# A change to a kernel

A Trainium2 kernel in Tile. Each change is traced through the code before it is run; then its result is given, and at the end why.

## The inputs

From the reference program:

~~~python
D_MODEL = 1024
BATCH = 1
SEQ = 1024
DEPTH = 2
N_A_LAYERS = DEPTH // 2
N_B_LAYERS = DEPTH - N_A_LAYERS
MLA_HEADS = 8
QK_NOPE = 128
QK_ROPE = 64
V_HEAD = 128
Q_LORA = 512
KV_LORA = 256
ROPE_THETA = 10000.0
DIFF_HEADS = 8
DIFF_HEAD = 64
DIFF_V = 2 * DIFF_HEAD
LAMBDA_STD = 0.1
D_FF = ((8 * D_MODEL // 3 + 255) // 256) * 256
EPS = 1e-6
Q_BLOCK = 128
NEG_INF = -1e30
kernel_name = "yoco_mla_diffattn_alibi_swiglu"
_drawn_inputs = setup_inputs
def setup_inputs(seed: int = 0) -> dict:
    key = jax.random.key(seed)
    ks = jax.random.split(key, 32)
    def w(k, shape, fan_in):
        return jax.random.normal(k, shape, jnp.float32) * (fan_in ** -0.5)
    def gain(k, shape):
        return 1.0 + 0.02 * jax.random.normal(k, shape, jnp.float32)
    nA, nB = N_A_LAYERS, N_B_LAYERS
    return {
        "x": jax.random.normal(ks[0], (BATCH, SEQ, D_MODEL), jnp.float32),
        "positions": jnp.broadcast_to(jnp.arange(SEQ, dtype=jnp.int32)[None, :], (BATCH, SEQ)),
        "attn_norm": gain(ks[1], (DEPTH, D_MODEL)),
        "ffn_norm": gain(ks[2], (DEPTH, D_MODEL)),
        "final_norm": gain(ks[3], (D_MODEL,)),
        "mla_w_dq": w(ks[4], (nA, D_MODEL, Q_LORA), D_MODEL),
        "mla_q_norm": gain(ks[5], (nA, Q_LORA)),
        "mla_w_uq": w(ks[6], (nA, Q_LORA, MLA_HEADS * (QK_NOPE + QK_ROPE)), Q_LORA),
        "mla_w_dkv": w(ks[7], (nA, D_MODEL, KV_LORA + QK_ROPE), D_MODEL),
        "mla_kv_norm": gain(ks[8], (nA, KV_LORA)),
        "mla_w_ukv": w(ks[9], (nA, KV_LORA, MLA_HEADS * (QK_NOPE + V_HEAD)), KV_LORA),
        "mla_w_o": w(ks[10], (nA, MLA_HEADS * V_HEAD, D_MODEL), MLA_HEADS * V_HEAD),
        "diff_kv_norm": gain(ks[11], (D_MODEL,)),
        "diff_w_k": w(ks[12], (D_MODEL, DIFF_HEADS * 2 * DIFF_HEAD), D_MODEL),
        "diff_w_v": w(ks[13], (D_MODEL, DIFF_HEADS * DIFF_V), D_MODEL),
        "diff_w_q": w(ks[14], (nB, D_MODEL, DIFF_HEADS * 2 * DIFF_HEAD), D_MODEL),
        "diff_lambda_q1": LAMBDA_STD * jax.random.normal(ks[15], (nB, DIFF_HEAD), jnp.float32),
        "diff_lambda_k1": LAMBDA_STD * jax.random.normal(ks[16], (nB, DIFF_HEAD), jnp.float32),
        "diff_lambda_q2": LAMBDA_STD * jax.random.normal(ks[17], (nB, DIFF_HEAD), jnp.float32),
        "diff_lambda_k2": LAMBDA_STD * jax.random.normal(ks[18], (nB, DIFF_HEAD), jnp.float32),
        "diff_subln": gain(ks[19], (nB, DIFF_V)),
        "diff_w_o": w(ks[20], (nB, DIFF_HEADS * DIFF_V, D_MODEL), DIFF_HEADS * DIFF_V),
        "ffn_w_gate_up": w(ks[21], (DEPTH, D_MODEL, 2 * D_FF), D_MODEL),
        "ffn_w_down": w(ks[22], (DEPTH, D_FF, D_MODEL), D_FF),
    }
def setup_inputs(seed=0):
    import zlib
    import numpy as np
    out = dict(_drawn_inputs(seed))
    spreads = {}
    factors = {'attn_norm': 4.331,
     'final_norm': 8.993,
     'mla_q_norm': 8.0,
     'mla_kv_norm': 8.0,
     'diff_kv_norm': 3.66,
     'diff_lambda_k2': 3.642,
     'diff_subln': 39.089,
     'ffn_norm': 8.0,
     'diff_lambda_q1': 3.07,
     'diff_lambda_k1': 4.261}
    for name, (base, spread) in spreads.items():
        noise = np.random.default_rng([zlib.crc32(name.encode()), seed]).standard_normal(out[name].shape)
        drawn = base * np.exp(spread * noise) if base else spread * noise
        out[name] = __import__('jax').numpy.asarray(drawn.astype(out[name].dtype))
    for name, factor in factors.items():
        out[name] = (out[name] * factor).astype(out[name].dtype)
    return out
~~~

## The kernel

This version passes the check below. Parts that the changes do not touch are left out, as marked.

~~~python
from contextlib import ExitStack
from itertools import chain
import numpy as np
import concourse.bass as bass
import concourse.tile as tile
from concourse import mybir
from concourse.masks import make_identity
from concourse._compat import with_exitstack
F32 = mybir.dt.float32
F32R = mybir.dt.float32r
I32 = mybir.dt.int32
AF = mybir.ActivationFunctionType
ALU = mybir.AluOpType
AX = mybir.AxisListType
PSUM = bass.MemoryType.PSUM
DRAM = bass.MemoryType.DRAM
P = 128
D = 1024
# ... lines 19 to 53 left out
        part = (rest // unit) * unit
        out.append(float(part))
        rest -= part
        grid -= 7
    return out
class Lazy:
    def __init__(self, tile_, ap):
        self.tile, self.ap = tile_, ap
    def __getitem__(self, key):
        return Lazy(self.tile, self.ap[key])
    @property
    def shape(self):
        return self.ap.shape
    def rearrange(self, *a, **k):
        return Lazy(self.tile, self.ap.rearrange(*a, **k))
    def bitcast(self, dtype):
        return Lazy(self.tile, self.ap.bitcast(dtype))
    def to_broadcast(self, shape):
        return Lazy(self.tile, self.ap.to_broadcast(shape))
    def unsqueeze(self, axis):
        return Lazy(self.tile, self.ap.unsqueeze(axis))
    def settle(self):
        t = self.tile
        if t.real is None:
            t.real = t.place.tile(t.shape, t.dtype, t.name)
        base = t.real if t.dtype == self.ap.dtype else t.real.bitcast(self.ap.dtype)
        return bass.AP(base.tensor, self.ap.offset, self.ap.ap)
class Held:
    def __init__(self, ring, kind, shape=None, dtype=None, name=None):
        self.ring, self.kind, self.shape, self.dtype, self.name = ring, kind, shape, dtype, name
        self.place, self.real, self.left, self.end = None, None, 0, 0.0
class Place:
    def __init__(self, pool, tag):
        self.pool, self.tag, self.last = pool, tag, None
    def tile(self, shape, dtype, name):
        self.last = self.pool.real.tile(shape, dtype, name=name, tag=self.tag, bufs=1)
        return self.last
class Pool:
    def __init__(self, plan, real, bufs, space):
        self.plan, self.real, self.bufs, self.space = plan, real, bufs, space
        self.places, self.turn, self.rings = {}, {}, {}
    def tile(self, shape, dtype, name, tag=None, bufs=None):
        if self.space == DRAM or tag is None:
            return self.real.tile(shape, dtype, name=name)
        places = self.tag(tag, bufs)
        if not self.plan.on:
            i = self.turn[tag] = (self.turn.get(tag, -1) + 1) % len(places)
            return places[i].tile(shape, dtype, name)
        made, ring = self.rings.get(tag, (None, None))
        if made is not self.plan.log:
            ring = Ring(self.plan, places)
            self.rings[tag] = self.plan.log, ring
        return self.plan.ask(ring, shape, dtype, name)
    def borrow(self, tag, places):
        self.tag(tag).extend(places)
    def tag(self, tag, bufs=None):
        if tag not in self.places:
            self.places[tag] = [Place(self, f"{tag}.{i}") for i in range(bufs or self.bufs)]
        return self.places[tag]
class Ring:
    def __init__(self, plan, places, most=None):
        self.n, self.most = len(places), most or {}
        self.waiting, self.held, self.places, self.psum = {}, {"before": 0}, [], places[0].pool.space == PSUM
        for p in places:
            plan.hold(self, p)
    def free_at(self, t):
        k = t.kind
        first = self.waiting[k][: len(self.places)]
        if t not in first or self.held[k] + first.index(t) >= self.most.get(k, 99):
            return None
        kept = sum(1 for q, w in self.waiting.items() if q != k and w and not self.held[q])
        if len(self.places) - first.index(t) <= (kept if self.n > 1 else 0):
            return None
        return min(at for at, _ in self.places)
    def take(self, t):
        i = min(range(len(self.places)), key=lambda i: self.places[i][0])
        t.place = self.places.pop(i)[1]
        self.waiting[t.kind].remove(t)
        self.held[t.kind] += 1
    def give(self, t):
# ... lines 134 to 143 stand in the diff
        for e in self.ENGINES:
            setattr(self, e, _Engine(self, e))
    def start(self, dram):
        self.on, self.ops, self.log, self.direct, self.rank, self.stream, self.dram = True, [], {}, {}, 0, "main", dram
    def hold(self, ring, place):
        t = Held(ring, "before")
        if place.last is not None:
            t = self.direct.setdefault(place.last.tensor.name, t)
        else:
            self.direct[id(place)] = t
        t.ring, t.place = ring, place
        ring.held["before"] += 1
    def ask(self, ring, shape, dtype, name, kind=None):
        kind = kind or self.stream
        t = Held(ring, kind, shape, dtype, name)
        ring.waiting.setdefault(kind, []).append(t)
        ring.held.setdefault(kind, 0)
        key = (tuple(shape), dtype)
        if key not in self.shapes:
            self.shapes[key] = self.dram.real.tile(shape, dtype, name="shape")
        return Lazy(t, self.shapes[key])
    @staticmethod
    def region(ap, on_chip):
        size = mybir.dt.size(ap.dtype)
        dims = list(ap.ap)
        if not on_chip:
            return (0, 1, ap.offset * size, (ap.offset + sum((n - 1) * s for s, n in dims) + 1) * size)
        row = mybir.dt.size(ap.tensor.dtype)
        for n in ap.tensor.shape[1:]:
            row *= n
        p, f = divmod(ap.offset * size, row)
        return (p, p + dims[0][1], f, f + (sum((n - 1) * s for s, n in dims[1:]) + 1) * size)
    def record(self, engine, name, args, kw):
        op = Op()
        op.engine, op.n, op.rank = engine, len(self.ops), self.rank
        op.after, op.before, op.tiles, op.ready = set(), [], [], 0.0
        old = lambda a: a.settle() if isinstance(a, Lazy) and a.tile.real is not None else a
        args, kw = [old(a) for a in args], {k: old(a) for k, a in kw.items()}
        aps = [a for a in chain(args, kw.values()) if isinstance(a, (Lazy, bass.AP))]
        outs = [a for k, a in kw.items() if k in ("out", "accum_out")]
        if "out" not in kw:
            outs.insert(0, args[0])
        if name == "tensor_tensor_reduce":
            outs.append(args[-1])
        for a in aps:
            writes = any(a is o for o in outs)
            if isinstance(a, Lazy):
                t = key = a.tile
                r = self.region(a.ap, True)
            else:
                key = a.tensor.name
                r = self.region(a, a.space != DRAM)
                t = None if a.space == DRAM else self.direct.setdefault(key, Held(None, "before"))
            if t is not None and t not in op.tiles:
                op.tiles.append(t)
                t.left += 1
            keep = []
            for e in self.log.setdefault(key, []):
                q, w, other = e
                meet = q[0] < r[1] and r[0] < q[1] and q[2] < r[3] and r[2] < q[3]
                if meet and (w or writes) and other is not op:
                    op.after.add(other)
                if not (writes and r[0] <= q[0] and q[1] <= r[1] and r[2] <= q[2] and q[3] <= r[3] and other is not op):
                    keep.append(e)
            keep.append((r, writes, op))
            self.log[key] = keep
        shape = lambda a: a.ap if isinstance(a, Lazy) else a
        n = 1
        for s in outs[0].shape[1:]:
# ... lines 213 to 219 stand in the diff
        op.call = call
# ... lines 221 to 243 stand in the diff
        while len(order) < len(self.ops):
            best = None
# ... lines 246 to 252 stand in the diff
                            at = None if f is None or at is None else max(at, f)
                    if at is not None:
                        mine.append((at, op))
                if mine:
                    first = min(at for at, _ in mine)
                    at, op = min((c for c in mine if c[0] <= first + 1e-6), key=lambda c: (c[1].rank, c[1].n))
                    if best is None or at < best[0]:
                        best = at, op
# ... lines 261 to 267 stand in the diff
                t.left -= 1
                t.end = max(t.end, end + op.late)
                if t.left == 0 and t.ring is not None:
                    t.ring.give(t)
            for o in op.before:
                o.ready = max(o.ready, end + (op.late if o.engine != op.engine or op.engine == "sync" else self.SELF[op.engine]))
                left[o] -= 1
                if not left[o]:
                    ready[o.engine].append(o)
            order.append(op)
        self.on = False
        with self.tc.manual_schedule():
            for op in order:
                op.call()
class _Engine:
    def __init__(self, plan, name):
        self._plan, self._name = plan, name
    def __getattr__(self, name):
        plan, engine = self._plan, self._name
        if plan.on:
            return lambda *args, **kw: plan.record(engine, name, args, kw)
        put = lambda a: a.settle() if isinstance(a, Lazy) else a
        real = getattr(getattr(plan.nc, engine), name)
        return lambda *args, **kw: real(*map(put, args), **{k: put(a) for k, a in kw.items()})
@with_exitstack
def trunk(ctx: ExitStack, tc: tile.TileContext, A: dict):
    nc = Plan(tc)
    def pool(name, bufs=1, stack=ctx, **kw):
        return Pool(nc, stack.enter_context(tc.tile_pool(name=name, bufs=bufs, **kw)), bufs, kw.get("space"))
    const = pool("const")
    dram = pool("dram", space=DRAM)
    mm = pool("mm", 3, space=PSUM)
    ident = const.tile([P, P], F32, name="ident")
    make_identity(tc.nc, ident)
    ones = const.tile([P, 64], F32, name="ones")
    nc.vector.memset(ones, 1.0)
    gains = const.tile([P, N_GAIN], F32, name="gains")
    warm = const.tile([P, 1], F32, name="warm")
    nc.scalar.activation(warm, ones[:, 0:1], AF.Square)
    def gain(which, k):
        c = GAINS[which] + k
        return gains[:, c : c + 1]
    rt = dict(reuse_waits="tile")
    o_hi = dram.tile([HEADS, P, S], F32R, name="o_hi")
    o_lo = dram.tile([HEADS, P, S], F32R, name="o_lo")
    h_spill = dram.tile([2, KT, P, HF], F32, name="h_spill")
    h_mid = dram.tile([2, KT, P, HF], F32, name="h_mid")
    banks = [None, {}]
    def bank(name="ps"):
        if nc.on:
            return nc.ask(banks[0], [P, HF], F32, name, banks[1].get(name))
        return mm.tile([P, HF], F32, name=name, tag="mm")
    def f32(ap):
        return ap.bitcast(F32)
    def move(dst, src):
        nc.sync.dma_start(out=f32(dst), in_=f32(src))
    def split(dst_hi, dst_lo, src, scale=1.0, sub=None):
        nc.scalar.activation(dst_hi, src, AF.Copy, scale=scale)
        if isinstance(scale, float) and scale == 1.0:
            (sub or nc.vector).tensor_tensor(dst_lo, src, f32(dst_hi), ALU.subtract)
        else:
            nc.vector.scalar_tensor_tensor(dst_lo, src, scale, f32(dst_hi), ALU.mult, ALU.subtract)
    def mm3(ps, parts):
        n = len(parts)
        for i, (lh, ll, rh, rl) in enumerate(parts):
            nc.tensor.matmul(ps, lhsT=lh, rhs=rh, start=i == 0, stop=False)
            nc.tensor.matmul(ps, lhsT=lh, rhs=rl, start=False, stop=False)
            nc.tensor.matmul(ps, lhsT=ll, rhs=rh, start=False, stop=i == n - 1)
    small = pool("small", 2)
    def rsqrt(v, w):
        y, z, t = (small.tile([P, w], F32, name=n, tag=f"{n}{w}") for n in ("rsy", "rsz", "rst"))
        nc.vector.tensor_scalar(y.bitcast(I32), v.bitcast(I32), -0.5, 1597463007.0, ALU.mult, ALU.add)
        nc.vector.tensor_tensor(z, y, y, ALU.mult)
        nc.vector.tensor_tensor(z, z, v, ALU.mult)
        nc.vector.tensor_scalar(t, z, 0.375, -1.25, ALU.mult, ALU.add)
        nc.vector.tensor_tensor(t, t, z, ALU.mult)
        nc.vector.scalar_tensor_tensor(y, t, 1.875, y, ALU.add, ALU.mult)
        nc.vector.tensor_tensor(z, y, y, ALU.mult)
        nc.vector.tensor_tensor(z, z, v, ALU.mult)
        nc.vector.tensor_scalar(z, z, -0.5, 1.5, ALU.mult, ALU.add)
# ... lines 348 to 350 left out
    z1 = pool("z1", **rt)
    def in_xa(i, s):
        return s >= 2 or i == 0
    class Tags:
        def __init__(self, where, **names):
            self.where, self.names, self.turn = where, names, {}
        def tile(self, shape, dtype, name, tag, bufs=None):
            places = self.names[tag]
            i = self.turn[tag] = self.turn.get(tag, -1) + 1
            place = places[i % len(places)]
            return self.where(place).tile(shape, dtype, name=name, tag=place, **({"bufs": 1} if place[0] == "h" else {}))
# ... lines 362 to 367 left out
    class Norm:
# ... lines 369 to 371 left out
        def add(self, src, adder=None):
            if self.ss is None:
                self.ss = self.tmp.tile([P, HF], F32, name="ss", tag="ss", bufs=2)[:, : self.width]
                nc.scalar.activation(self.ss, src, AF.Square)
            else:
                sq = self.tmp.tile([P, HF], F32, name="sq", tag=self.tag)[:, : self.width]
                nc.scalar.activation(sq, src, AF.Square)
# ... lines 379 to 382 left out
        def invert(self):
# ... lines 384 to 389 left out
            if self.eps is None:
# ... lines 391 to 415 left out
    with tc.using_default_side("right"):
        late = pool("late", stack=l0)
    krh = late.tile([P, S], F32R, name="krh")
    krl = late.tile([P, S], F32R, name="krl")
    mask = late.tile([P, S], F32, name="mask")
# ... lines 421 to 429 left out
    mm2 = pool("mm2a", 3, stack=right, space=PSUM)
    mm2.borrow("mm2", mm.tag("mx", 1))
    spare = [f"x{i}{s}" for i in (5, 6) for s in (2, 3)]
    tmpa = Tags(lambda q: {"ss": norma, "r": norma, "craw": crawp, "t": norma}.get(q) or (wa_p if q[0] == "w" else early(q)), kraw=("z5",), ss=("ss",), r=("r",), craw=("craw",),
                t=("z6", "z7", "z8", "z9", "t", "t"), xh=[q + "h" for q in spare], xl=[q + "l" for q in spare],
                y=[f"wa{part}{k}" for k in range(4, 8) for part in "hl"], rot=[q + part for q in spare for part in "hl"])
    def trig_tables():
# ... lines 437 to 452 left out
        def less(dst, src, k, c):
            nc.vector.scalar_tensor_tensor(dst, k, -c, src, ALU.mult, ALU.add)
        def near(dst, src, c):
            nc.vector.tensor_scalar(dst, src, c, MAGIC, ALU.mult, ALU.add)
# ... lines 457 to 511 left out
            split(wh[:, a:b], wl[:, a:b], raw[:, a:b], sub=nc.vector if k < 2 else nc.gpsimd)
        wa_h.append(wh)
        wa_l.append(wl)
    def norm_bank(name):
        return mm2.tile([P, HF], F32, name=name, tag="norm", bufs=1)
    def compressed(f, acc, r):
        tok = slice(f * HF, (f + 1) * HF)
        kinds = (("q", Q_LORA, 0, NQ, cqh, cql), ("kv", KV_LORA, NQ, NC_, ckh, ckl))
        norms, raws = [], []
        for which, dim, lo_n, n_t, _, _ in kinds:
            norms.append(Norm(tmpa, dim, fast=f == 1, bank=bank if f else norm_bank))
            for n in range(lo_n, lo_n + n_t):
                c = tmpa.tile([P, HF], F32, name="craw", tag="craw", bufs=6)
                nc.vector.tensor_tensor(c, acc[n], r, ALU.mult)
                norms[-1].add(c)
                raws.append(c)
        kraw = tmpa.tile([P, HF], F32, name="kraw", tag="kraw")
        nc.vector.tensor_tensor(kraw, acc[NA - 1], r, ALU.mult)
        for norm in norms:
            yield
            norm.invert()
        for norm, (which, _, lo_n, n_t, dst_h, dst_l) in zip(norms, kinds):
            yield
            rr = norm.spread()
            for n in range(n_t):
                t = tmpa.tile([P, HF], F32, name="cn", tag="t")
                nc.vector.scalar_tensor_tensor(t, raws[lo_n + n], gain(which, n), rr, ALU.mult, ALU.mult)
                split(dst_h[n][f], dst_l[n][f], t)
        m1 = tmpa.tile([P, HF], F32, name="m1", tag="t")
        m2 = tmpa.tile([P, HF], F32, name="m2", tag="t")
        nc.vector.tensor_tensor(m1[0:64], kraw[0:64], cs[0:64, tok], ALU.mult)
        nc.vector.tensor_tensor(m2[0:64], kraw[64:128], cs[64:128, tok], ALU.mult)
        nc.vector.tensor_tensor(m1[0:64], m1[0:64], m2[0:64], ALU.add)
        split(krh[0:64, tok], krl[0:64, tok], m1[0:64])
        for t in (krh, krl):
            move(t[64:128, tok], t[0:64, tok])
        yield
    def rotary(g, f, ws):
        tok = slice(f * HF, (f + 1) * HF)
        px = []
        for wh, wl in ws:
            ps = mm2.tile([P, HF], F32, name="psr", tag="mm2")
            mm3(ps, [(wh[:, k * P : (k + 1) * P], wl[:, k * P : (k + 1) * P], cqh[k][f], cql[k][f]) for k in range(NQ)])
            px.append(ps)
        for i, (sgn, a, b) in enumerate(((ALU.subtract, c4, s4), (ALU.add, s4, c4))):
            t1 = tmpa.tile([P, HF], F32, name="t1", tag="rot")
            t2 = tmpa.tile([P, HF], F32, name="t2", tag="rot")
            nc.vector.tensor_tensor(t1, px[0], a[:, tok], ALU.mult)
            nc.vector.tensor_tensor(t2, px[1], b[:, tok], ALU.mult)
            nc.gpsimd.tensor_tensor(t1, t1, t2, sgn)
            yh = tmpa.tile([P, HF], F32R, name="yh", tag="y")
            yl = tmpa.tile([P, HF], F32R, name="yl", tag="y")
            split(yh, yl, t1)
            for part, y in ((i, yh), (2 + i, yl)):
                move(qr_d[part, 4 * g : 4 * g + 4, :, tok].rearrange("h f t -> (h f) t"), y)
    def rotary_weights(g):
        ws = []
        for i in range(2):
            raw = wa_p.tile([P, NQ * P], F32, name="wrr", tag="war", bufs=3)
            nc.sync.dma_start(out=raw, in_=A["wuqr"][2 * g + i])
            wh = wa_p.tile([P, NQ * P], F32R, name="wrh", tag=f"wah{2 * g + i}")
            wl = wa_p.tile([P, NQ * P], F32R, name="wrl", tag=f"wal{2 * g + i}")
            split(wh, wl, raw)
            ws.append((wh, wl))
        return ws
    TRIG = (0, 6)
    LEAD, INV, STEP = 4, (5, 6), {(1, 2), (1, 3), (1, 4), (1, 5), (1, 6)}
    before = iter(())
    w0 = Tags(early, raw=("z0", "z1"), hi=("z2", "z3"), lo=("z4", "z5"), khi=("z6", "z7"), klo=("z8", "z9"))
    def weight(src, width, k=""):
        raw = w0.tile([P, HF], F32, "wraw", "raw")[:, :width]
        nc.sync.dma_start(out=raw, in_=src)
        wh = w0.tile([P, HF], F32R, "whi", k + "hi")[:, :width]
        wl = w0.tile([P, HF], F32R, "wlo", k + "lo")[:, :width]
        split(wh, wl, raw, sub=nc.gpsimd)
        return wh, wl
    heads = {}
    def project_early():
        st = heads[0] = {}
        st["wq"] = weight(A["wuqn"][0], NQ * P)
# ... lines 592 to 597 stand in the diff
        wh, wl = st["w" + nm]
        srch, srcl, n = (cqh, cql, NQ) if nm == "q" else (ckh, ckl, NC_)
        return [(wh[:, k * P : (k + 1) * P], wl[:, k * P : (k + 1) * P], srch[k][f], srcl[k][f]) for k in range(n)]
    for f in range(2):
        acc = [mm2.tile([P, HF], F32, name="acc", tag="mm2") for _ in range(4)] + [bank() for _ in range(3)]
        norm = Norm(tmpa, D, adder=nc.gpsimd if f else nc.vector, bank=norm_bank)
        after = []
        for k in range(KT):
            if (f, k) == TRIG:
                c4, s4, cs = trig_tables()
                causal_mask()
            if (f, k) in STEP:
                next(before, None)
            x = xt[k]
            xh = tmpa.tile([P, HF], F32R, name="xh", tag="xh")
            xl = tmpa.tile([P, HF], F32R, name="xl", tag="xl")
            split(xh, xl, x, scale=gain("attn0", k))
            for i in range(0 if k == 0 else k + LEAD, min(k + LEAD + 1, KT)):
                norm.add(xt[i])
            if k == INV[f]:
                norm.invert()
                r = norm.spread()
            if f == 0:
                after.append(load_x(1, k))
            for n in range(NA):
                cols = slice(n * P, (n + 1) * P)
                nc.tensor.matmul(acc[n], lhsT=wa_h[k][:, cols], rhs=xh, start=k == 0, stop=False)
                nc.tensor.matmul(acc[n], lhsT=wa_h[k][:, cols], rhs=xl, start=False, stop=False)
                nc.tensor.matmul(acc[n], lhsT=wa_l[k][:, cols], rhs=xh, start=False, stop=k == KT - 1)
        for _ in before:
            pass
        xt = after
        before = compressed(f, acc, r)
        next(before)
    ws = [rotary_weights(g) for g in range(2)]
    rotary(0, 0, ws[0])
    next(before), next(before)
    rotary(1, 0, ws[1])
    next(before)
    for _ in before:
        pass
    for g in range(2):
        rotary(g, 1, ws[g])
    project_early()
    nc.finish()
    right.close()
    def score_chunks(w):
        off = 128 if w == 640 else 0
        out, a = [], 0
        while a < w:
            b = min(w, a + HF - (off + a) % HF)
            out.append((a, b, off))
            a = b
        return out
    PAIRW = 2 * P
    qk = pool("qk0", 2, stack=l0, **rt)
    vp = pool("v0", 16, stack=l0, **rt)
    att = pool("att0", 2, stack=l0, **rt)
    scp = pool("sc0", 2, stack=l0, space=PSUM, **rt)
    class Transposed:
        def __init__(self, pool_):
            self.pool, self.hi, self.lo = pool_, {}, {}
        def take(self, p, qt):
            qs = slice((qt % 2) * P, (qt % 2 + 1) * P)
            for g in range(0, qt + 1, 4):
                n = min(4, qt + 1 - g)
                if g not in self.hi:
                    self.hi[g] = self.pool.tile([P, 4, PAIRW], F32R, name="pth", tag="pth", bufs=3)
                    self.lo[g] = self.pool.tile([P, 4, PAIRW], F32R, name="ptl", tag="ptl", bufs=3)
                tp = bank("tp").rearrange("p (k c) -> p k c", k=4)
                for i in range(n):
                    nc.tensor.transpose(tp[:, i, :], p[:, (g + i) * P : (g + i + 1) * P], ident)
                split(self.hi[g][:, :n, qs], self.lo[g][:, :n, qs], tp[:, :n, :])
        def values(self, ps, vh, vl, c):
            last = 2 * c + 1
            for kt in range(last + 1):
                qs = slice(P, PAIRW) if kt == last else slice(0, PAIRW)
                ph = self.hi[kt // 4 * 4][:, kt % 4, qs]
                pl = self.lo[kt // 4 * 4][:, kt % 4, qs]
                nc.tensor.matmul(ps[:, qs], lhsT=vh[kt], rhs=ph, start=kt == 0, stop=False)
# ... lines 678 to 684 left out
    def project0(h):
# ... lines 686 to 697 left out
        def proj(nm, f):
            tok = slice(f * HF, (f + 1) * HF)
            ps = st.get((nm, f))
            if ps is None:
# ... lines 702 to 723 left out
    def scores0(h, qt):
# ... lines 725 to 727 left out
        ps = scp.tile([P, S], F32, name="sc", tag="sc")
# ... lines 729 to 741 left out
        nc.scalar.activation(p[:, :w], sc, AF.Exp, bias=nmax[:, 0:1], scale=-1.0, accum_out=tot)
# ... lines 743 to 747 left out
        ps = bank("pso")[:, :PAIRW]
# ... lines 749 to 760 left out
    def out_weight(layer, n, raw=None, pair=None):
        ws = []
        for i in range(2):
            src = A[f"wo{layer}"][n, :, i * HF : (i + 1) * HF]
            if pair is not None:
                t, w = raw(src), pair()
            else:
                t = out_w.tile([P, HF], F32, "wr", "raw")
                nc.sync.dma_start(out=t, in_=src)
# ... lines 770 to 817 left out
    def attention(layer, project, scores, out, order, att, resid):
# ... lines 819 to 827 left out
        def run(*tasks, due=10**6):
            nc.rank, rank = due + 1e-6 * len(nc.ops), nc.rank
# ... lines 830 to 832 left out
            nc.rank, nc.stream = rank, "main"
        def attend(h, qts):
            trs = {}
            for qt in qts:
                nc.rank += 1
# ... lines 838 to 845 left out
        for h in range(HEADS):
            todo = project(h) if h else first
            rest += todo.get("late", ())
            tasks = [*todo["qka"], *todo["qkb"]] + ([*todo["v0"], *todo["v1"]] if h % 2 == 0 else [])
            n_qk = len(todo["qka"]) + len(todo["qkb"])
            for i, t in enumerate(tasks):
                if h or i >= FIRST[layer]:
                    run(t, due=nc.rank - (QK_DUE[layer] if i < n_qk else V_DUE[layer]))
# ... lines 854 to 857 left out
        run(*rest, due=nc.rank - LATE)
# ... lines 859 to 869 left out
    GROUPS = ((0, 1), (2, 3, 4), (5, 6, 7), (8, 9, 10))
    SLOTS = (0, 1, 2, 3, 0, 1, 2, 3, 0, 1, 2)
    def block_tail(layer, half, resid, last, side_work=None, ahead=None, meanwhile=None):
# ... lines 873 to 877 left out
        mm2 = pool(f"mmf{layer}", stack=body, space=PSUM, **rt)
# ... lines 879 to 889 left out
        def dtile(i, s):
            return xtile(*DOWN.get((i, s), (i, s)))
        def wtile():
            return [wp.tile([P, HF], F32R, name="w" + part, tag="w" + part, bufs=8) for part in "hl"]
        def raw(src=None, np_=4):
            t = wp.tile([P, HF], F32, name="wr", tag="wr", bufs=8)
            if src is not None:
                nc.sync.dma_start(out=t[:, : np_ * P], in_=src)
# ... lines 898 to 921 left out
        for n, ps in zip(range(KT - 2, KT), half.banks):
# ... lines 923 to 944 left out
        class Columns:
# ... lines 946 to 948 left out
            def block(self, i):
                if self.b[i] is None:
# ... lines 951 to 969 left out
            def get(self, i):
                while self.forms[i] is None:
                    j = next(self.order)
                    src = self.form(j)
                    w = self.np * P
                    hi, lo = (t[:, :w] for t in (self.kept[j]() if j in self.kept else wtile()))
                    split(hi, lo, src[:, :w])
                    self.forms[j] = hi, lo
                return self.forms[i]
        def product(ps, i, cols, xs, start=True):
            wh, wl = cols.get(i)
# ... lines 981 to 987 left out
        extra = {1: (("z2", "z3"), ("z4", "z5"), ("z6", "z7")), 5: (("h20", "h21"), ("h30", "h31"), ("z8", "z9")), 6: (("z10", "z11"), ("z12", "z13"), ("h60", "h70"))}
        quarters = {}
        def quarter_operands(i, src, eng):
            more = [[(hp if q[0] == "h" else zpool(q)).tile([P, HF], F32R, name=f"x{part}", tag=q) for q, part in zip(pair, "hl")] for pair in extra[i]]
            for k in range(2):
                f0, f2 = src(k), src(k + 2)
# ... lines 994 to 1001 left out
            view = lambda tiles, c: [[t[:, c] for t in pair] for pair in tiles]
            s2, s3, s4 = ([[t[:, c] for t in pair] for c in (L, R)] for pair in more)
            quarters[i] = [view(x[i][:2], L), view(x[i][2:], L), s4, view(x[i][2:], R), view(x[i][:2], R), s2, s3]
        def quarter_products(i, w0, w1, d0, d1):
# ... lines 1006 to 1011 left out
            for s in (w0, t13, t24, w1):
                w = wtile()
                c = R if s is w1 else slice(0, HF)
# ... lines 1015 to 1044 left out
        def up(p):
# ... lines 1046 to 1048 left out
            a, c, s1, s2, s5, sg, late = ([None, None] for _ in range(7))
            def step(m, i):
# ... lines 1051 to 1070 left out
                if i == 4:
# ... lines 1072 to 1075 left out
                    late[m] = [cols[m].form(i) for i in (5, 6)]
# ... lines 1077 to 1089 left out
            quarter_products(5, late[0][0], late[1][0], *s2)
# ... lines 1091 to 1094 left out
            quarter_products(6, late[0][1], late[1][1], *sg)
# ... lines 1096 to 1137 left out
        def down_last(g, xs):
            norms = [Norm(tags, D, fast=True, bank=acc_c)]
            kept = []
            for n in range(4):
# ... lines 1142 to 1162 left out
                cols.get(6)
            banks = {}
            def second(n, i, c):
                if i == 4:
                    banks[n] = acc_a() if n % 2 or meanwhile is not None else bank("pb")
# ... lines 1168 to 1172 left out
            parts = [slice(0, HF)] if meanwhile is not None else [L, R]
            steps = [(0, 4), (1, 4), (2, 4), (0, 6), (1, 6), (3, 4), (2, 6), (3, 6)]
            first, norm = iter(()), norms[0]
            later = 0 if meanwhile is not None else 1
            for c in parts:
                before, norm = norm, Norm(tags, D, fast=True, bank=acc_c, width=c.stop - c.start)
                second(*steps[0], c), second(*steps[1], c)
                before.invert()
# ... lines 1181 to 1184 left out
                r = before.spread()
                first = chain(first, last(0, h[0], r, raw) if before is norms[0] else last(1, h[1], r, raw, L))
                for s in steps[3:]:
                    second(*s, c)
                    done(*s, c, norm, nc.gpsimd if s != steps[-1] else None)
                    nc.rank += later
                    next(first, None)
                    nc.rank -= later
            fill = meanwhile() if meanwhile is not None else iter(())
# ... lines 1194 to 1199 left out
            nc.rank += later
            for _ in chain(first, fill):
                pass
            nc.rank -= later
# ... lines 1204 to 1225 left out
        def prepare(xs, free, pairs):
            for p in free:
# ... lines 1228 to 1258 left out
        for i, src in ((5, h[0][4:]), (6, h[1][4:])):
            for k in range(4):
                x[i][k] = xtile(i, k)
                c = L if k < 2 else slice(0, HF)
                split(*(t[:, c] for t in x[i][k]), src[k][:, c], sub=nc.vector if i == 5 else nc.gpsimd)
            quarter_operands(i, src.__getitem__, nc.vector if i == 5 else nc.gpsimd)
        def whole(k):
            t = zpool("z0").tile([P, HF], F32, name="whole", tag=f"z{k // 2}")
            nc.gpsimd.tensor_tensor(t, *map(f32, x[1][k]), ALU.add)
            return t
        CUT = 2 if side_work is None else 4
        xs = [[] for _ in range(7)]
        for p in range(NJ // 2):
            if p == 2 and side_work is not None:
# ... lines 1273 to 1289 left out
        for g in range(len(GROUPS) - 1):
            after = [[] for _ in range(7)]
            taken = [SLOTS[p] for p in GROUPS[g]]
            free = [p for p in GROUPS[g + 1] if SLOTS[p] not in taken]
            more = [p for p in GROUPS[g + 1] if p not in free]
            side = prepare(after, free, more)
            for n in range(4):
                i = 0
                for _ in down(g, n, xs):
                    next(side, None)
                    if n == 3:
                        for p in more:
                            place(after, p, i)
                    i += 1
            xs = after
        if ahead is not None:
# ... lines 1306 to 1313 left out
    def positions_and_lambda(z):
        def parts(t, w, dst):
            for d, dt, at in ((dst[0], mybir.dt.int16, 1), (dst[1], mybir.dt.uint16, 0)):
                nc.vector.tensor_copy(d, t.bitcast(dt).rearrange("p (w two) -> p w two", two=2)[:, :, at])
# ... lines 1318 to 1352 left out
    def weight1(src, which, k0, n, width):
# ... lines 1354 to 1357 left out
        for i in range(2):
            raw = z1.tile([P, HF], F32, name="wr", tag=f"z{i}")
            nc.sync.dma_start(out=raw, in_=src[:, i * HF : (i + 1) * HF])
# ... lines 1361 to 1390 left out
        waiting = []
# ... lines 1392 to 1411 left out
    scp = pool("sc1", 2, stack=l1, space=PSUM, **rt)
    heads.clear()
    def project1(h):
# ... lines 1415 to 1469 left out
        late = []
        v1 = [lambda k=k: vproj(k) for k in range(4, 8)]
        if h == HEADS - 2:
            late, v1 = [vprep, *v1], []
        if h == 0:
            qka, qkb = [pk, pq, lambda: both_use(0)], [lambda: both_use(1)]
        elif h == HEADS - 1:
            qka, qkb = [pk, pq, k0, q0], []
            late = [lambda: prep("k", True), k1, lambda: prep("q", True), q1]
        else:
            qka, qkb = [pk, k0, k1], [pq] + ([q0, q1] if order1(h)[0] == 0 else [q1, q0])
        return {
# ... lines 1482 to 1485 left out
            "late": late,
        }
    def scores1(h, qt):
# ... lines 1489 to 1497 left out
        for j in range(2):
# ... lines 1499 to 1509 left out
            nc.scalar.activation(p[:, :w], sc, AF.Exp, bias=nmax[:, 0:1], scale=-1.0, accum_out=tot)
# ... lines 1511 to 1520 left out
        ps = bank("pso")[:, :PAIRW]
# ... lines 1522 to 1559 left out
def _columns(w, n):
    k, cols = w.shape
# ... lines 1562 to 1598 left out
def kernel(**inputs):
# ... lines 1600 to 1603 left out
    A = {n: nc.dram_tensor(n, a.shape, mybir.dt.from_np(a.dtype), kind="ExternalInput").ap() for n, a in arrays.items()}
    A["out"] = nc.dram_tensor("out", (2, KT, P, HF), F32, kind="ExternalOutput").ap()
# ... lines 1606 to 1610 left out
~~~

## The check

Each version is built for the chip and then run in the instruction-level simulator with its race detector on. The run must end, and the outputs must be finite and agree with the reference within bounds. A version can fail by a data race, a semaphore race, a deadlock, NaN or inf, wrong values, a read of memory that it has not written, or a refusal by the build. The simulator fills memory that was never written with NaN and refuses most reads of bytes that still belong to an earlier tile. Tile gives a tile its slot at its first write; tiles of one tag take their slots in the order in which the code first writes them, while other ready work may be reordered; a deadlock over slots is found when the kernel is built. The race detector takes semaphore waits and drains, with what follows from them, as order. Queue order serves between TensorE's matmuls and transposes, except in the row-tile case below; on another engine it does not order a compute instruction's write after an earlier compute instruction's read, whatever the distance. It also counts as data races, when nothing orders them, two engines on one PSUM bank and 32-partition quadrant, reads included; two matmuls from different row tiles of one tiling mode into one bank and quadrant; and two Pool instructions in which different Q7 cores both read or both write the same 16 partitions, the cores being counted from each operand's start partition. A wait on an engine's compute instruction covers its earlier compute instructions. Most reads of SBUF or PSUM bytes last written under another tensor's name are refused, padding included.

## Change 1, to the kernel above

~~~diff
--- before.py
+++ after.py
@@ -134,10 +134,10 @@
         self.places.append((t.end, t.place))
         self.held[t.kind] -= 1
 class Op:
-    __slots__ = ("engine", "call", "us", "late", "after", "before", "ready", "rank", "tiles", "n")
+    __slots__ = ("engine", "call", "us", "late", "after", "before", "ready", "rank", "tiles", "n", "port", "at")
 class Plan:
     ENGINES = ("tensor", "vector", "scalar", "gpsimd", "sync")
-    HOP = 0.5
+    HOP = {"tensor": 0.22, "vector": 0.14, "scalar": 0.15, "gpsimd": 0.13}
     SELF = {"tensor": 0.0, "vector": 0.13, "scalar": 0.15, "gpsimd": 0.15}
     def __init__(self, tc):
         self.tc, self.nc, self.on, self.rank, self.log, self.shapes = tc, tc.nc, False, 0, None, {}
@@ -213,7 +213,14 @@
             n *= s
         src = next((a for a in chain(args[1:], [kw[k] for k in ("in_", "lhsT") if k in kw]) if isinstance(a, (Lazy, bass.AP))), outs[0])
         psum = src.tile.ring.psum if isinstance(src, Lazy) else src.space == PSUM
-        op.us, op.late = self.cost(engine, name, n, shape(src).dtype, psum, "accum_out" in kw, 4 * n * outs[0].shape[0])
+        ins = [a for a in aps if not any(a is o for o in outs)]
+        wide = [a for a in ins if a.shape[-1] > 1 or len(a.shape) > 2]
+        on_sbuf = [a for a in wide if (not a.tile.ring.psum if isinstance(a, Lazy) else a.space not in (PSUM, DRAM))]
+        out_sbuf = not outs[0].tile.ring.psum if isinstance(outs[0], Lazy) else outs[0].space != PSUM
+        op.port = engine == "gpsimd" or engine == "vector" and (
+            len(on_sbuf) > 1 or out_sbuf and len(on_sbuf) == len(wide) and name in ("tensor_scalar", "tensor_copy", "memset"))
+        short = engine == "sync" and any(d.ap[-1][0] != 1 for d in map(shape, aps) if d.space == DRAM)
+        op.us, op.late = self.cost(engine, name, n, shape(src).dtype, psum, len(ins) - len(wide), "accum_out" in kw, 4 * n * outs[0].shape[0], short)
         def call():
             put = lambda a: a.settle() if isinstance(a, Lazy) else a
             return getattr(getattr(self.nc, engine), name)(*map(put, args), **{k: put(a) for k, a in kw.items()})
@@ -221,23 +228,30 @@
         for o in op.after:
             o.before.append(op)
         self.ops.append(op)
-    def cost(self, engine, name, n, dtype, psum, accum, size):
+    def cost(self, engine, name, n, dtype, psum, scalars, accum, size, short):
+        late = self.HOP.get(engine)
         if engine == "tensor":
             if name == "transpose":
-                return 0.107, self.HOP
-            return n * (1 if dtype == F32R else 6 if n <= 64 else 8) / 2400, self.HOP
+                return 0.109, late
+            if dtype == F32R:
+                return max(0.11, (n + 32) / 2400), late
+            return 2 * max(0.11, (2 * n + 32) / 2400), late
         if engine == "scalar":
-            return (0.05 if psum else 0.09) + n / 1200 + 0.19 * accum, self.HOP
+            return (0.06 if psum else 0.1) + n / 1200 + 0.09 * min(1, scalars) + 0.1 * accum, late + 0.1 * accum
         if engine == "vector":
-            return 0.067 + n / 960 + 0.063 * (name == "scalar_tensor_tensor" and not psum), self.HOP
+            if name in ("tensor_scalar", "tensor_copy", "memset") and not psum:
+                n /= 2
+            extra = 0.07 if name == "tensor_tensor_reduce" else 0.0
+            return 0.067 + n / 960 + 0.063 * min(1, scalars) + extra, late + extra
         if engine == "gpsimd":
-            return (0.245 + n / 1200 if name == "tensor_scalar" else 0.15 + n / 475), self.HOP
-        return max(0.45, size / 360e3), 2.2
+            return (0.235 + n / 1200 if name != "tensor_tensor" else 0.14 + n / 460), late
+        return max(0.45, size / 360e3), 8.0 if short else 3.0
     def finish(self):
         for t in self.direct.values():
             if t.ring is not None and t.left == 0:
                 t.ring.give(t)
         free = {e: 0.0 for e in self.ENGINES}
+        port = 0.0
         left = {op: len(op.after) for op in self.ops}
         ready = {e: [op for op in self.ops if op.engine == e and not left[op]] for e in self.ENGINES}
         order = []
@@ -246,7 +260,7 @@
             for e in self.ENGINES:
                 mine = []
                 for op in ready[e]:
-                    at = max(op.ready, free[e])
+                    at = max(op.ready, free[e], port if op.port else 0.0)
                     for t in op.tiles:
                         if t.place is None and t.ring is not None:
                             f = t.ring.free_at(t)
@@ -261,7 +275,10 @@
             assert best is not None, "the plan is stuck"
             at, op = best
             ready[op.engine].remove(op)
+            op.at = at
             end = free[op.engine] = at + op.us
+            if op.port:
+                port = end
             for t in op.tiles:
                 if t.place is None and t.ring is not None:
                     t.ring.take(t)
@@ -592,6 +609,7 @@
         st["wk"] = weight(A["wuk"][0], NC_ * P, "k")
         for nm, f in EARLY:
             ps = st[nm, f] = bank("psp")
+            ps.tile.left += 1
             mm3(ps, projection(nm, f, st))
     EARLY = (("k", 0), ("q", 0), ("k", 1))
     def projection(nm, f, st):
~~~

### Trace

1. The diff, hunk by hunk.
 - `Op.__slots__` gains `port` and `at`. `HOP` turns from a float into a dict of four engines.
 - `record` computes `ins`, `wide`, `on_sbuf`, `out_sbuf`, `op.port` and `short`, and passes more arguments to `cost`.
 - `cost` gets new times and `late` values. `finish` gets a local `port`.
 - The choice in `finish` takes `max(op.ready, free[e], port if op.port else 0.0)`.
 - After the choice, `op.at = at` and `port = end` are set.
 - `project_early` adds `ps.tile.left += 1` on three PSUM banks of tag `mm`.
 No device instruction, shape, operand or semaphore is added. The emission order and the place given to each tile can change.

2. Do the new attributes exist? `op.port` is written in `record` for every op before `self.ops.append(op)`, and `finish` reads it later. `op.at` is written once. Both are in `__slots__`, so neither raises.

3. Is a stale `self.HOP` left as a number? Its printed uses were all in `cost`, and all are replaced. `late = self.HOP.get(engine)` gives None for `sync`, but the sync return is `8.0 if short else 3.0`, so None is never added to anything. The scalar and vector branches add floats to 0.15 and 0.14. Dependent times use `op.late`, a float in every branch.

4. Can the operand classification fail? `a.tile.ring.psum` is read only for a `Lazy`. Each `Lazy` comes from `ask`, which builds `Held(ring, ...)` with a real ring. The ringless `Held(None, "before")` belongs to plain APs, which go to `a.space`. A tile settled in an earlier plan passes through `old` first and becomes a `bass.AP`. A memset has empty `ins` and `wide`, so 0 == 0 and it counts as a port op.

5. `short` looks at `d.space == DRAM` over `map(shape, aps)`. Is that right for on-chip Lazies? Their `.ap` is a view of `self.dram.real.tile(...)`, so an on-chip Lazy also passes the DRAM filter. A unit last step gives False, and another step would give a late of 8.0. The result is only an estimated time. `d.ap[-1][0]` is the step of a pair, the same structure `region` unpacks with `for s, n in dims`. No hazard arises.

6. Can different times give an illegal order? An op enters `ready` only when `left[o]` is zero, and that counts every overlapping read/write pair found by `record`. A place is taken only after `give`, which needs `t.left == 0`, so every op on the former tile already stands in `order`. The emitted calls are topological in data and slots whatever the costs. Tile then places the semaphores for that order.

7. Can the port term stall the loop? `port` is a finite past end time, so it only raises `at`. It never makes `at` None. Each turn still finds an op if one was eligible.

8. Can another order make a ring stick? `free_at` admits `t` only if it is among the first `len(places)` waiting. With 3 free and waiters A, B, C, taking C leaves 2 places for A and B; taking B then leaves 1 for A. With one kind, a later tile never takes an earlier one's place. For several kinds, `kept` and `most` also act; the `most` values and attention's kinds are in left-out lines, so eligibility there under the new times cannot be counted.

9. Now `ps.tile.left += 1`. Is `ps` a Lazy? `project_early()` runs before `nc.finish()`, and the tiles around it are made while the plan is on. `bank` then returns `nc.ask(...)`, a Lazy with `.tile`. First trip ("k", 0): NC_ = 256/128 = 2 parts, 6 matmuls, so left is 1 + 6 = 7 and falls to 1. Middle trip ("q", 0): 4 parts, 12 matmuls, 13 falls to 1. Last trip ("k", 1): again 7 falls to 1. `give` is never called for the three.

10. Does withholding three banks starve anyone? `mm` has 3 places. Earlier requests are `acc[4..6]` for f = 0 and f = 1 and the f = 1 compressed norms through `bank=bank if f`. All are asked before `project_early`, the last call before `finish`. By step 8 they are served first and freed after their last reads. The f = 1 accumulators end at the multiplies by `r`, including `acc[NA - 1]`. Three places then serve exactly three `psp` tiles. PSUM totals 3 (mm) + 3 (mm2a) + 1 (mx) + 1 (norm) = 8 banks, unchanged.

11. What did the old rule permit? With `left` reaching 0 after the last matmul, the first `psp` place returned to the ring and the third `psp` could take it before the attention had read the first. The added count excludes that: the three land in three distinct places, and each is `place.last`. In the next plan `hold` does `self.direct.setdefault(place.last.tensor.name, t)`. A read of a settled `st[nm, f]` reaches the same key and holds the bank until that read. That relies on a new Ring per plan. The lines assigning `banks[0]` are left out, but `hold` registers into `direct`, which `start` clears, so the printed design builds a ring after each start.

12. Could reordered matmuls break written-bits? Per the Trainium skill's PSUM page, a start matmul clears the bits of the whole bank on its quadrants, so two open groups in disjoint columns of one bank would lose a partial sum. `region` sees disjoint columns as independent. Every printed `mm3` and `acc[n]` group covers its whole tile. In `values` the start is at kt = 0 over the full pair width, and the later half-width matmul overlaps it. The `tp` transposes accumulate nothing. The half-bank products of `block_tail` have their flags in left-out lines, so that place stays open.

13. PSUM conflicts between engines: Tile serializes any same-bank pair of two engines within a tile, different live tiles are in separate banks, and any reuse goes through a release that Tile waits for. A changed place choice only changes which release is waited on. No new Pool operand or start partition appears, so the Q7 counting meets the same operand pairs.

14. Are values touched? Arithmetic operands are unchanged, and accumulation into one bank region stays in recorded order because overlapping writes depend on each other. Rounding therefore stays the same.

15. Weighing. No certain fault was found. The riskiest new state is the three banks never returned in the first plan; it closes with `project_early()` standing last before `nc.finish()`, with three places for three tiles. What remains possible is a stuck plan with several kinds in one ring, then half-bank groups interleaved by the new times. The forecast is a pass.

Verdict before the run: it passes the check (chance of passing: 84 in 100).

### Result

The version passed the check. It also gave the right result on a Trainium2 chip.

## Why change 1 passed

A near version deadlocked:

~~~text
DeadlockException: Deadlock detected!
Tile psp_1247 (needed by I-1248, InstMatmult from kernel.py::226) is waiting for a slot of tag 'mm.1' of pool 'mm' (bufs=1); all of that tag's slots are held by psp_1115.
Tile wraw_1412 (needed by I-1413, InstDMACopy from kernel.py::226) is waiting for a slot of tag 'z0.0' of pool 'z1' (bufs=1); all of that tag's slots are held by wraw_1344.
If the tiles on a line above must be live at the same time, raise bufs= for their tag or give some of them another tag.
  line 1621, in kernel: with tile.TileContext(nc) as tc:
~~~

From that version to this one:

~~~diff
--- before.py
+++ after.py
@@ -138,5 +138,5 @@
 class Plan:
     ENGINES = ("tensor", "vector", "scalar", "gpsimd", "sync")
-    HOP = 0.5
+    HOP = {"tensor": 0.22, "vector": 0.14, "scalar": 0.15, "gpsimd": 0.13}
     SELF = {"tensor": 0.0, "vector": 0.13, "scalar": 0.15, "gpsimd": 0.15}
     def __init__(self, tc):
@@ -230,18 +230,20 @@
         self.ops.append(op)
     def cost(self, engine, name, n, dtype, psum, scalars, accum, size, short):
+        late = self.HOP.get(engine)
         if engine == "tensor":
             if name == "transpose":
-                return 0.109, self.HOP
+                return 0.109, late
             if dtype == F32R:
-                return max(0.108, (n + 32) / 2400), self.HOP
-            return 2 * max(0.11, (2 * n + 32) / 2400), self.HOP
+                return max(0.11, (n + 32) / 2400), late
+            return 2 * max(0.11, (2 * n + 32) / 2400), late
         if engine == "scalar":
-            return (0.165 if psum else 0.2) + n / 1200 + 0.09 * min(1, scalars) + 0.19 * accum, self.HOP
+            return (0.06 if psum else 0.1) + n / 1200 + 0.09 * min(1, scalars) + 0.1 * accum, late + 0.1 * accum
         if engine == "vector":
             if name in ("tensor_scalar", "tensor_copy", "memset") and not psum:
                 n /= 2
-            return 0.14 + n / 960 + 0.06 * min(1, scalars) + 0.16 * (name == "tensor_tensor_reduce"), self.HOP
+            extra = 0.07 if name == "tensor_tensor_reduce" else 0.0
+            return 0.067 + n / 960 + 0.063 * min(1, scalars) + extra, late + extra
         if engine == "gpsimd":
-            return (0.26 + n / 1200 if name != "tensor_tensor" else 0.17 + n / 460), self.HOP
+            return (0.235 + n / 1200 if name != "tensor_tensor" else 0.14 + n / 460), late
         return max(0.45, size / 360e3), 8.0 if short else 3.0
     def finish(self):
@@ -608,4 +610,5 @@
         for nm, f in EARLY:
             ps = st[nm, f] = bank("psp")
+            ps.tile.left += 1
             mm3(ps, projection(nm, f, st))
     EARLY = (("k", 0), ("q", 0), ("k", 1))
~~~

The easiest place to break was the `mm` ring in the first plan. The three tiles of `EARLY` are filled there, but their readers are recorded only in the attention's plan. `finish` returns a place when `t.left == 0`, and `left` counts only ops of the present plan. `take` then picks the place with the earliest estimated end, so the cost model decides whether a later `psp` takes the place of an unread one.

The near version lacked `ps.tile.left += 1` and had other costs. Its message shows the result: `psp_1247` waits for `mm.1`, held by `psp_1115`. Another `psp` had been given that place while the readers of `psp_1115` stood later in the program. The `wraw_1412` wait on `z0.0` is likely a consequence; the message does not say.

With the added count, 7, 13 and 7 fall to 1, `give` is never reached, and the three tiles fill three places. The next plan's `hold` and `direct` tie their release to the real reads.

The deciding rule comes from the code and the message. The kernel before the change has no such count; only where its estimated times let the tiles fall protected it. Whether the new times alone would also have passed is not run.

The trace in hindsight. The forecast was right. Steps 9 to 11 decided it, and step 11 named the reuse that the near version then showed. Recounted: 1 + 6 = 7, 1 + 12 = 13, and 3 + 3 + 1 + 1 = 8 banks.

Step 6 is false in "topological in data and slots whatever the costs": `left` omits later plans' readers, and the near version's order deadlocked over a slot. Step 10 is false in "they are served first": `free_at` admits any of the first `len(places)` waiters, so a `psp` may precede a waiting norm bank whenever the free places outnumber the tiles waiting ahead of it; two free places suffice behind one norm bank.

Steps 8 and 12 left `most`, the attention's kinds and the half-bank flags open, and step 11 inferred how `banks[0]` is set. The build and the chip run settle these for this order only.

To carry over. When a planner's cost model changes, check every tile that is filled in one plan and read in a later one: where another tile of its ring can still take its place before those reads, the place must be held, as here by a count, because estimated times alone may hand it to another tile.
